# A change to a kernel

A Trainium2 kernel in raw Bass. Each change is traced through the code before it is run; then its result is given, and at the end why.

## The inputs

From the reference program:

~~~python
D_MODEL = 1024
BATCH = 1
SEQ = 512
DEPTH = 2
CHUNK = 64
HEAD_DIM = 64
A_HEADS = 8
A_KV_HEADS = 2
A_GROUP = A_HEADS // A_KV_HEADS
A_WINDOW = 128
A_WIN_CHUNKS = A_WINDOW // CHUNK
A_Q = A_HEADS * HEAD_DIM
A_KV = A_KV_HEADS * HEAD_DIM
B_HEADS = 8
B_HEAD_SIZE = 64
B_DIM = B_HEADS * B_HEAD_SIZE
R_DECAY = 64
R_ICLR = 64
R_VRES = 32
R_GATE = 128
B_GN_EPS = 64e-5
B_IN = 3 * B_DIM + R_DECAY + R_ICLR + R_GATE
EVEN_IN = A_Q + 2 * A_KV + B_IN
EVEN_OUT = A_Q + B_DIM
C_HEADS = 8
C_QK_DIM = 64
C_V_DIM = 2 * C_QK_DIM
C_DIM = C_HEADS * C_V_DIM
C_QK_COLS = C_HEADS * 2 * C_QK_DIM
ODD_IN = 2 * C_QK_COLS + C_DIM
SUBLN_EPS = 1e-5
Q_BLOCK = 128
D_FF = 2816
CONV_W = 3
LN_EPS = 1e-5
DEEPNORM_ALPHA = (2.0 * DEPTH) ** 0.25
DEEPNORM_BETA = (8.0 * DEPTH) ** -0.25
N_EVEN = (DEPTH + 1) // 2
N_ODD = DEPTH // 2
NEG_INF = -1e30
kernel_name = 'hybrid_swa_rwkv7_diffattn_encoder'
~~~

The reference program's inputs, by name, type and shape:

~~~text
x: float32 [1, 512, 1024]
ln_g: float32 [2, 2, 1024]
ln_b: float32 [2, 2, 1024]
ev_w_in: float32 [1, 1024, 2560]
ev_sinks: float32 [1, 8]
ev_mu: float32 [1, 1792]
ev_w0: float32 [1, 512]
ev_w2: float32 [1, 64, 512]
ev_a0: float32 [1, 512]
ev_a2: float32 [1, 64, 512]
ev_g2: float32 [1, 128, 512]
ev_k_k: float32 [1, 512]
ev_k_a: float32 [1, 512]
ev_r_k: float32 [1, 8, 64]
ev_gn_g: float32 [1, 512]
ev_gn_b: float32 [1, 512]
ev_v0: float32 [0, 512]
ev_v1: float32 [0, 512, 32]
ev_v2: float32 [0, 32, 512]
ev_w_out: float32 [1, 1024, 1024]
od_w_in: float32 [1, 1024, 3072]
od_lam: float32 [1, 4, 64]
od_subln_g: float32 [1, 128]
od_w_out: float32 [1, 1024, 1024]
ffn_w_up: float32 [2, 1024, 5632]
ffn_conv_w: float32 [2, 3, 5632]
ffn_conv_b: float32 [2, 5632]
ffn_w_down: float32 [2, 2816, 1024]
~~~

## The kernel

This version passes the check below. Parts that the changes do not touch are left out, as marked.

~~~python
import math
from contextlib import ExitStack
import concourse.bass as bass
from concourse import mybir
ALU = mybir.AluOpType
ACT = mybir.ActivationFunctionType
F32 = mybir.dt.float32
F32R = mybir.dt.float32r
I32 = mybir.dt.int32
U8 = mybir.dt.uint8
AX_X = mybir.AxisListType.X
P = 128
SEQ = 512
NT = SEQ // P
D = 1024
KT = D // P
DEPTH = 2
HD = 64
HEADS = 8
# ... lines 20 to 24 left out
EVEN_IN = B0 + 3 * B_DIM + 256
MU_TILES = (EVEN_IN - B0) // P
C_QK = 1024
F = 2816
FT = F // P
ALPHA = (2.0 * DEPTH) ** 0.25
LN_EPS = 1e-5
GN_EPS = 64e-5
SUBLN_EPS = 1e-5
LAM_INIT = 0.8 - 0.6 * math.exp(-0.3)
# ... lines 35 to 37 left out
SLAB = 2048
COLS = SLAB // KT
ROWS = SLAB // D
W_IN0 = 0
W_OUT0 = W_IN0 + EVEN_IN // COLS
W_UP0 = W_OUT0 + KT // ROWS
W_DN0 = W_UP0 + FT
W_IN1 = W_DN0 + FT // ROWS
W_OUT1 = W_IN1 + 3 * C_QK // COLS
W_UP1 = W_OUT1 + KT // ROWS
W_DN1 = W_UP1 + FT
W_END = W_DN1 + FT // ROWS
# ... lines 50 to 52 left out
N_CHAN = 30
N_CONV = 4 * 2 * FT
CONV_HALF = N_CONV // 2
# ... lines 56 to 70 left out
                now.append((kind, (t - lag) // 4))
        steps.append(now)
    return steps
# ... lines 74 to 79 stand in the diff
    with ExitStack() as ctx:
        def sb(name, shape, dt=F32, where=ctx):
            return where.enter_context(nc.sbuf_tensor(name, shape, dt))
        def sem(name):
            return ctx.enter_context(nc.semaphore(name))
        bank_pair = [ctx.enter_context(nc.psum_tensor(f"bank_pair{i}", [P, 2, 512], F32)) for i in range(4)]
        bank = [bank_pair[i // 2][:, i % 2, :] for i in range(8)]
        x_tok = sb("x_tok", [P, NT, D])
        w_raw = sb("w_raw", [P, 2, SLAB])
        w_hi = sb("w_hi", [P, 2, SLAB], F32R)
        w_lo = sb("w_lo", [P, 2, SLAB], F32R)
        ident = sb("ident", [P, P])
# ... lines 92 to 96 left out
        chan = sb("chan", [P, N_CHAN])
        one_minus = sb("one_minus", [P, N_CHAN])
        conv = sb("conv", [P, DEPTH, N_CONV])
# ... lines 100 to 104 left out
        sub_g = sb("sub_g", [P, 1])
        half_neg = sb("half_neg", [P, HEADS])
        w0_row = sb("w0_row", [1, B_DIM])
        ones_row = sb("ones_row", [1, P])
        small = sb("small", [P, 160])
        with ExitStack() as xs:
            xt_hi = sb("xt_hi", [P, KT, SEQ], F32R, xs)
            xt_lo = sb("xt_lo", [P, KT, SEQ], F32R, xs)
        tok = sb("tok", [P, 4, NT, B_DIM])
        A_TOK, B_TOK, K_TOK, V_TOK = range(4)
        with ExitStack() as m0:
# ... lines 116 to 127 left out
            with ExitStack() as u:
                prow = sb("prow", [P, 5, P], F32, u)
# ... lines 130 to 165 left out
        with ExitStack() as m2:
# ... lines 167 to 170 left out
            yt1 = sb("yt1", [P, KT, SEQ], F32, m2)
# ... lines 172 to 181 left out
        rs = y_tok[0:HEADS, :]
        neg_max = small[:, 0:4].rearrange("p (b m) -> p b m", b=2)
        den = small[:, 4:8].rearrange("p (b m) -> p b m", b=2)
# ... lines 185 to 191 stand in the diff
        gn_v = small[:, 76:84]
        cn = small[:, 84:100].rearrange("p (j n) -> p j n", j=4)
        zsc = small[:, 100:112].rearrange("p (j n) -> p j n", j=4)
# ... lines 195 to 201 stand in the diff
        w_landed = [sem(f"w_landed{i}") for i in range(2)]
        hi_done = sem("hi_done")
        lo_done = sem("lo_done")
        half_slab = sem("half_slab")
        consts_pool = sem("consts_pool")
        consts_dve = sem("consts_dve")
# ... lines 208 to 210 left out
        xt_l = sem("xt_l")
        mixed = sem("mixed")
        tile0_free = sem("tile0_free")
# ... lines 214 to 242 left out
        yt_done = sem("yt_done")
        act_split_h = sem("act_split_h")
# ... lines 245 to 251 stand in the diff
        conv_d = sem("conv_d")
        silu_a = sem("silu_a")
        tile1_a = sem("tile1_a"); tile1_d = sem("tile1_d")
        dve_at = sem("dve_at")
# ... lines 256 to 263 left out
        def w_cols(t, n):
            return t[:, slot(n), :].rearrange("p (k c) -> p k c", k=KT)
        def w_pair(t, n):
            return t[:, slot(n), :].rearrange("p (u k c) -> p u k c", u=2, k=KT)
        def w_rows(t, n):
            return t[:, slot(n), :].rearrange("p (r c) -> p r c", r=ROWS)
        block = ctx.enter_context(nc.Block())
        @block.sync
        def _(sp):
            def load(n, first, dst, src, at=0):
                sp.dma_start(dst, src).then_inc(w_landed[slot(first)], 16)
            def raw_free(n, late=True):
                if late:
                    sp.wait_ge(lo_done, n - 1)
# ... lines 278 to 283 left out
            def rows_slab(base, w, n0, i, s):
                n = base + n0 + s
                sp.wait_ge(lo_done, n - 1 + 2 * i)
# ... lines 287 to 292 left out
            def up(base, w):
                wv = w.rearrange("(k p) c -> p k c", p=P)
                with sp.Fori(0, FT // 2) as i:
                    for s in range(2):
                        sp.wait_ge(lo_done, base + s - 1 + 2 * i)
                        for u in range(2):
                            sp.dma_start(w_pair(w_raw, base + s)[:, u], wv[:, :, bass.ds(i * 2 * P + s * P + u * F, P)]) \
                                .then_inc(w_landed[slot(base + s)], 16)
# ... lines 301 to 309 left out
            with sp.Fori(0, (W_OUT1 - W_IN1) // 2) as i:
                for s in range(2):
                    sp.wait_ge(lo_done, W_IN1 + s - 1 + 2 * i)
                    for h in range(2):
                        sp.dma_start(w_cols(w_raw, W_IN1 + s)[:, 4 * h:4 * h + 4, :],
                                     in1[:, 4 * h:4 * h + 4, bass.ds(i * 2 * COLS + s * COLS, COLS)]) \
                            .then_inc(w_landed[slot(W_IN1 + s)], 16)
            out_rows(W_OUT1, od_w_out[0])
            up(W_UP1, ffn_w_up[1])
            down(W_DN1, ffn_w_down[1])
            for n in range(NT):
                sp.wait_ge(ln_x, 3 * NT + n + 1)
                sp.dma_start(out[0, n * P:(n + 1) * P, :], x_tok[:, n, :]).then_inc(stored, 16)
            sp.wait_ge(stored, 16 * NT)
        @block.gpsimd
        def _(pool):
            at = [0]
            def link(ins):
                at[0] += 1
                ins.then_inc(pool_at, 1)
                pool.wait_ge(pool_at, at[0])
            def split(n, i=0):
                pool.wait_ge(hi_done, n + 1 + 2 * i)
                pool.tensor_tensor(w_lo[:, slot(n), :], w_raw[:, slot(n), :], w_hi[:, slot(n), :].bitcast(F32),
# ... lines 334 to 346 stand in the diff
            pool.memset(pairsel[:], 0.0).then_inc(pool_at, 1)
            at[0] = 4
            pool.wait_ge(pool_at, 4)
            pool.affine_select(out=ident[:], in_=ident[:], compare_op=ALU.not_equal, fill=1.0, base=0,
                               pattern=[[-1, P]], channel_multiplier=1).then_inc(consts_pool, 1)
            pool.iota(iota_i[:, 0, :], [[-1, 4 * P]], base=3 * P, channel_multiplier=1).then_inc(consts_pool, 1)
            pool.iota(iota_i[:, 1, 0:P], [[1, P]], base=0, channel_multiplier=-1).then_inc(consts_pool, 1)
            pool.iota(iota_i[:, 2, 0:P], [[1, P]], base=0, channel_multiplier=0).then_inc(consts_pool, 1)
            pool.iota(iota_i[:, 3, 0:P], [[0, P]], base=0, channel_multiplier=1).then_inc(consts_pool, 1)
            link(pool.affine_select(out=headsel[:], in_=headsel[:], compare_op=ALU.is_ge, fill=0.0, base=0,
                                    pattern=[[P, B_TILES], [-HD, HEADS]], channel_multiplier=1))
            pool.affine_select(out=headsel[:], in_=headsel[:], compare_op=ALU.is_ge, fill=0.0, base=HD - 1,
                               pattern=[[-P, B_TILES], [HD, HEADS]], channel_multiplier=-1).then_inc(consts_pool, 1)
            link(pool.affine_select(out=headsel_t[:], in_=headsel_t[:], compare_op=ALU.is_ge, fill=0.0, base=0,
                                    pattern=[[P, B_TILES], [1, P]], channel_multiplier=-HD))
            pool.affine_select(out=headsel_t[:], in_=headsel_t[:], compare_op=ALU.is_ge, fill=0.0, base=HD - 1,
# ... lines 363 to 366 left out
            pool.memset(half_neg[:], -0.5).then_inc(consts_pool, 1)
# ... lines 368 to 370 left out
            for n in range(W_UP0):
                split(n)
                if n == W_OUT0 + 1:
# ... lines 374 to 377 left out
                    for c in range(NT):
# ... lines 379 to 381 left out
                        pool.tensor_tensor(gn_v, gn_v, half_neg[:], ALU.pow).then_inc(gn_pool, 1)
# ... lines 383 to 385 left out
                        link(pool.tensor_tensor(y_tok[:], y_tok[:], gn_gb[:, 0, :], ALU.mult))
                        link(pool.tensor_tensor(y_tok[:], y_tok[:], gn_gb[:, 1, :], ALU.add))
                        pool.wait_ge(gn_dve, 4 * c + 4)
                        pool.tensor_tensor(y_tok[:], y_tok[:], tok[:, V_TOK, c, :], ALU.add).then_inc(gn_pool, 1)
            split(W_UP0)
            split(W_UP0 + 1)
            norm_round(0)
            with pool.Fori(0, (W_IN1 + 1 - W_UP0 - 2) // 2) as i:
                split(W_UP0 + 2, i)
                split(W_UP0 + 3, i)
            split(W_IN1 + 1)
            norm_round(1)
            with pool.Fori(0, (W_OUT1 - W_IN1 - 2) // 2) as i:
                split(W_IN1 + 2, i)
                split(W_IN1 + 3, i)
            split(W_OUT1)
            split(W_OUT1 + 1)
            for g in range(C_ITEMS // 4):
                pool.wait_ge(c_sq, 3 * g + 3)
                pool.tensor_tensor(rms, rms, half_neg[:, 0:4], ALU.pow).then_inc(c_rms, 1)
            for n in range(W_OUT1 + 2, W_UP1 + 2):
                split(n)
            norm_round(2)
            with pool.Fori(0, (W_END - W_UP1 - 3) // 2) as i:
                split(W_UP1 + 2, i)
                split(W_UP1 + 3, i)
            split(W_END - 1)
            norm_round(3)
        @block.scalar
        def _(act):
            at = [0]
            def link(ins):
                at[0] += 1
                ins.then_inc(act_at, 1)
                act.wait_ge(act_at, at[0])
            def split(n, i=0, first=False):
                act.wait_ge(w_landed[slot(n)], 32 * (n // 2 + 1) + 32 * i)
# ... lines 423 to 434 stand in the diff
            def attention(items, banks, tiles, s_max, s_exp, s_t, s_tout, scores, probs, negs, dens, pt, sink, target, scale):
                for now in attention_steps(items):
                    for kind, i in now:
                        if kind == "S":
                            act.wait_ge(s_max, i + 1)
                            width = tiles(i)
                            for m in range(2):
                                ins = act.activation(probs(i, m, width), scores(i, m, width), ACT.Exp,
                                                     bias=negs(i)[:, m:m + 1], accum_out=dens(i)[:, m:m + 1])
# ... lines 444 to 447 left out
                        elif kind in "TY":
# ... lines 449 to 454 left out
                            else:
# ... lines 456 to 458 left out
                                else:
                                    act.activation(target(i), src, ACT.Copy, scale=scale).then_inc(s_tout, 1)
            act.nop().then_inc(tile1_a, 4)
            for n in range(NT):
                act.dma_start(x_tok[:, n, :], x[0, n * P:(n + 1) * P, :]).then_inc(x_in[n], 16)
            rows = [(0, R_MU, ev_mu[0].rearrange("(t p) -> t p", p=P)),
# ... lines 465 to 468 left out
                    (0, N_CHAN, od_subln_g)]
            for k, r0, src in rows:
                act.dma_start(prow[r0:r0 + src.shape[0], k, :], src).then_inc(par_rows, 16)
            n_rows = len(rows)
            for l in range(DEPTH):
                src = ffn_conv_w[l].rearrange("w (t p) -> (w t) p", p=P)
                act.dma_start(prow[0:CONV_HALF, 1 + 2 * l, :], src[0:CONV_HALF]).then_inc(par_rows, 16)
                act.dma_start(prow[0:3 * 2 * FT - CONV_HALF, 2 + 2 * l, :], src[CONV_HALF:3 * 2 * FT]).then_inc(par_rows, 16)
                act.dma_start(prow[3 * 2 * FT - CONV_HALF:CONV_HALF, 2 + 2 * l, :],
# ... lines 478 to 484 left out
            act.dma_start(lam_in[:], od_lam[0].partition_broadcast(P)).then_inc(par_rows, 16)
            n_rows += 6
# ... lines 487 to 494 stand in the diff
            def mix_target(t):
                if t == 0:
# ... lines 497 to 503 left out
            act.wait_ge(consts_dve, 3)
            for s in range(W_OUT0):
                for c in range(2):
                    t = 2 * s + c
                    if t < MIX_COUNT:
                        act.wait_ge(half_slab, t + 1)
                        r = mix_row(t)
                        act.activation(mix_target(t), bank[t % 4][:], ACT.Copy, scale=one_minus[:, r:r + 1]).then_inc(mixed, 1)
                split(s + 2)
                if s == 1:
                    act.wait_ge(tile0_free, 4 + 2)
# ... lines 515 to 529 left out
            for j in range(B_TILES):
                act.wait_ge(centred, 3 * j + 3)
                act.activation(eneg[:, j], epos[:, j, :, 1:P + 1], ACT.Exp, scale=-1.0).then_inc(act_at, 1)
                at[0] += 1
                act.wait_ge(act_at, at[0])
# ... lines 535 to 541 left out
            def rw_step(n, step, h):
# ... lines 543 to 547 left out
                elif step[0] == "P":
                    dst, src = pp[:, h], bank[4 * h + 1][:].rearrange("p (a c) -> p a c", a=4)
                elif step == "HG":
# ... lines 551 to 563 left out
                    if step == "P6" and n > 0:
                        gn_transposed(n - 1)
            gn_transposed(NT - 1)
# ... lines 567 to 575 stand in the diff
                with act.Fori(0, FT // 2) as i:
                    for s in range(2):
                        for u, buf in enumerate((cu, cg)):
                            act.wait_ge(half_slab, 2 * (base + s) + u + 1 + 4 * i)
                            act.wait_ge(conv_d, layer * 5 * FT + 5 * s + 5 + 10 * i)
                            act.activation(buf[:, s, :], bank[2 * s + u][:], ACT.Identity,
                                           bias=cw[:, 3, u, bass.ds(2 * i + s, 1)],
                                           scale=cw[:, 2, u, bass.ds(2 * i + s, 1)]).then_inc(conv_a, 1)
                        split(base + 2 + s, i)
                        act.wait_ge(conv_d, 10 + layer * 5 * FT + 5 * s + 4 + 10 * i)
                        act.activation(cg[:, s, :], cg[:, s, :], ACT.Silu).then_inc(silu_a, 1)
                n_down = FT // ROWS - (2 if last else 0)
# ... lines 588 to 597 stand in the diff
                    split(W_IN1 + 2 + s, i)
            with act.Fori(0, 2) as i:
                for s in range(2):
                    for c in range(2):
                        act.wait_ge(half_slab, 2 * W_IN1 + 8 + 2 * s + c + 1 + 4 * i)
                        act.activation(kc[:, bass.ds(4 * i + 2 * s + c, 1), :].rearrange("p o t -> p (o t)"),
                                       bank[2 * s + c][:], ACT.Copy).then_inc(tile1_a, 1)
                    split(W_IN1 + 6 + s, i)
            with act.Fori(0, 2) as i:
                for s in range(2):
                    split(W_IN1 + 10 + s, i)
            attention(C_ITEMS, C_BANKS, lambda i: P * (i // 8 + 1), c_max, c_exp, c_t, c_tout,
                      lambda i, m, w: bank[(i % 2) * 2 + m][:, 0:w], lambda i, m, w: sc[:, i % 2, m, 0:w],
                      lambda i: neg_max[:, i % 2, :],
# ... lines 612 to 620 stand in the diff
                pe.matmul(psum, hi, rhi, start=start, stop=False)
                pe.matmul(psum, hi, rlo, start=False, stop=False)
                return pe.matmul(psum, lo, rhi, start=False, stop=stop)
            def x_transposed(r):
                for n in range(NT):
                    if r == 0:
                        pe.wait_ge(x_in[n], 16)
                    else:
                        pe.wait_ge(ln_x, (r - 1) * NT + n + 1)
                    for h in range(2):
                        for k in range(4):
# ... lines 632 to 638 stand in the diff
                    ins = three(psum, hi[:, k, c * P:(c + 1) * P], lo[:, k, c * P:(c + 1) * P], xt_hi[:, k, :],
                                xt_lo[:, k, :], k == 0, k == KT - 1)
# ... lines 641 to 657 stand in the diff
            def attention(items, banks, tiles, s_s, s_read, per, bias, s_p, s_t, s_tout, s_v, s_yout, s_y, score, probs, value, y):
                for now in attention_steps(items):
                    for kind, i in now:
                        nb = tiles(i) if kind in "STV" else 4
                        if kind == "S":
                            if i >= 2:
                                pe.wait_ge(s_read, per * (i - 1))
                            for m in range(2):
                                q, k = score(i, m)
                                ins = pe.matmul(bank[(i % 2) * 2 + m][:, 0:nb * P], q, k, start=True, stop=bias is None)
                            if bias is not None:
                                for m in range(2):
                                    ins = pe.matmul(bank[(i % 2) * 2 + m][:, 0:nb * P], *bias(i), start=False, stop=True)
                            ins.then_inc(s_s, 1)
                        elif kind in "TY":
# ... lines 673 to 677 left out
                            for b, blk in enumerate(blocks):
                                ins = pe.transpose(bank[4 + use % 2][:, b * P:(b + 1) * P], blk, ident[:])
                            ins.then_inc(s_t, 1)
                        elif kind == "V":
                            pe.wait_ge(s_tout, banks[("T", i)] + 1)
                            if i % 4 == 0 and i >= 8:
                                pe.wait_ge(s_yout, i // 4 - 1)
                            for dst, terms in value(i):
                                for b, (p, v) in enumerate(terms):
# ... lines 687 to 701 stand in the diff
                        t = 2 * s + c
                        pe.wait_ge(tile0_free, t + 1 + 4 * i)
                        column_tile(s, c, bank[t][:])
            pe.wait_ge(tile0_free, 24)
            for n in range(NT):
                ins = pe.transpose(bank[0][:, n * P:(n + 1) * P], va_ch[:, n * P:(n + 1) * P], ident[:])
            ins.then_inc(va_ps, 1)
            pe.wait_ge(va_out, 1)
            def a_score(i, m):
                n, j = i // 4, i % 4
                lo = max(n - 1, 0) * P
                return (qa[m * HD:(m + 1) * HD, j, n * P:(n + 1) * P],
                        kdup[m * HD:(m + 1) * HD, j // 2, lo:(n + 1) * P])
# ... lines 715 to 835 left out
            def gn_transposes(n):
                pe.wait_ge(gn_pool, 3 * (n + 1))
                for j in range(B_TILES):
                    ins = pe.transpose(bank[3][:, j * P:(j + 1) * P], y_tok[:, j * P:(j + 1) * P], ident[:])
# ... lines 840 to 848 left out
                pe.matmul(bank[4 + j][:], g2[:, j * P:(j + 1) * P], gate_in[:], start=True, stop=True).then_inc(gate_ps, 1)
            gn_transposes(NT - 1)
            pe.wait_ge(gated, B_TILES)
# ... lines 852 to 859 stand in the diff
                            pe.wait_ge(conv_d, layer * 5 * FT + 5 * s + 3 + u + 10 * i)
                            for k in range(KT):
# ... lines 862 to 867 stand in the diff
                with pe.Fori(0, (FT // ROWS - 3) // 2) as i:
                    for s in range(2):
                        row_tiles(dn + 1 + s, i, act_hi, act_lo, False, False, f0 + ROWS * (1 + s))
                for s in (FT // ROWS - 2, FT // ROWS - 1):
# ... lines 872 to 879 stand in the diff
                            t = 2 * s + c
                            if part == 0:
                                pe.wait_ge(tile1_d, t + 1 + 4 * i)
                            elif t == 0:
                                pe.wait_ge(tile1_d, 12)
# ... lines 885 to 887 left out
                            column_tile(W_IN1 + s, c, bank[t][:])
            with pe.Fori(0, 2) as i:
                for s in range(2):
                    n = W_IN1 + 8 + s
                    pe.wait_ge(lo_done, n + 1 + 2 * i)
                    pe.wait_ge(tile1_d, 10 + 2 * s + 4 * i)
                    hi, lo = w_cols(w_hi, n), w_cols(w_lo, n)
                    for t in range(NT):
                        dst = bank[4 + 2 * s + t // 2][:, (t % 2) * COLS:(t % 2 + 1) * COLS]
                        for k in range(KT):
                            th, tl = xt_hi[:, k, t * P:(t + 1) * P], xt_lo[:, k, t * P:(t + 1) * P]
# ... lines 899 to 901 left out
                        if t % 2:
                            ins.then_inc(half_slab, 1)
            pe.wait_ge(tile1_d, 20)
# ... lines 905 to 917 left out
            out_projection(W_OUT1, yt_hi1, yt_lo1, KT + FT)
            x_transposed(3)
            mlp(W_UP1, 1, 2 * KT + FT)
        @block.vector
        def _(dve):
            at = [0]
            def link(ins):
# ... lines 925 to 961 stand in the diff
                dve.tensor_copy(hi[:, s, :], src).then_inc(act_split_h, 1)
                dve.wait_ge(act_split_h, f + 1 + 2 * i)
                dve.tensor_tensor(lo[:, s, :], src, hi[:, s, :].bitcast(F32), ALU.subtract).then_inc(act_split, 1)
            def attention(items, scores, dist, s_s, s_bias, s_max, s_exp, prev, sink, slope, s_v, finish_item, finish_group):
                for now in attention_steps(items):
                    for kind, i in now:
                        if kind == "S":
                            dve.wait_ge(s_s, i + 1)
                            if sink:
                                if i >= 3:
                                    dve.wait_ge(prev, transposed_banks(items)[("T", i - 3)] + 1)
                                for m in range(2):
                                    o, d, b = scores(i, m)
                                    dve.scalar_tensor_tensor(out=o, in0=d, scalar=-SLOPES[slope(i, m)], in1=b,
                                                             op0=ALU.mult, op1=ALU.add).then_inc(s_bias, 1)
# ... lines 977 to 996 left out
            dve.nop().then_inc(tile0_free, 4)
            dve.nop().then_inc(conv_d, 10)
            dve.nop().then_inc(tile1_d, 4)
# ... lines 1000 to 1012 left out
            link(dve.tensor_tensor(mask_t[:, 0, :], iota_i[:, 2, 0:P], iota_i[:, 3, 0:P], ALU.bitwise_xor))
            for k in range(LEVELS + 1):
# ... lines 1015 to 1025 stand in the diff
            dve.wait_ge(squashed, 1)
# ... lines 1027 to 1033 stand in the diff
                if t == 1:
                    return gate_in[:]
                j, which = (t - 2) % 4, (t - 2) // 4
# ... lines 1037 to 1039 left out
            for t in range(MIX_COUNT):
                dve.wait_ge(mixed, t + 1)
                o, r = mix_target(t), mix_row(t)
                dve.scalar_tensor_tensor(out=o[:, 1:SEQ], in0=bank[t % 4][:, 0:SEQ - 1], scalar=chan[:, r:r + 1],
                                         in1=o[:, 1:SEQ], op0=ALU.mult, op1=ALU.add).then_inc(tile0_free, 1)
            for t in range(MIX_COUNT, MIX_COUNT + 4):
                dve.wait_ge(half_slab, t + 1)
                dve.tensor_scalar(qa[:, t - MIX_COUNT, :], bank[t % 4][:], HD ** -0.5, None, ALU.mult).then_inc(tile0_free, 1)
            dve.wait_ge(half_slab, 19)
# ... lines 1049 to 1051 left out
            ins.then_inc(tile0_free, 1)
            dve.wait_ge(half_slab, 20)
            dve.tensor_copy(va_ch[:], bank[3][:]).then_inc(tile0_free, 1)
# ... lines 1055 to 1078 left out
            for j in range(B_TILES):
# ... lines 1080 to 1084 left out
                dve.tensor_tensor(epos[:, j, :, 1:P + 1], ls, cn[:, j, :].unsqueeze(2).to_broadcast([P, NT, P]),
                                  ALU.subtract).then_inc(centred, 1)
            dve.tensor_tensor(zsc, cn[:, :, 0:NT - 1], cn[:, :, 1:NT], ALU.add).then_inc(centred, 1)
# ... lines 1088 to 1156 left out
            def group_norm(n, part):
# ... lines 1158 to 1166 left out
                elif part == 1:
                    dve.wait_ge(gn_pool, 3 * n + 1)
                    link(dve.tensor_reduce(gn_v, s8, AX_X, ALU.add))
                    dve.tensor_scalar(gn_v, gn_v, 1.0 / HD, GN_EPS, ALU.mult, ALU.add).then_inc(gn_dve, 1)
# ... lines 1171 to 1189 left out
            def out_projection(base, yt, hi, lo, f0):
                dve.wait_ge(gated, B_TILES) if f0 == 0 else None
                for f in range(KT):
                    row_tile(yt[:, f, :], hi, lo, f0 + f, 0, f % 2, 2 * base + f - 1 if f >= 2 else None)
            def mlp(base, layer, f0):
                cw = conv[:, layer, :].rearrange("p (w u f) -> p w u f", w=4, u=2)
                with dve.Fori(0, FT // 2) as i:
                    for s in range(2):
                        done = 10 + layer * 5 * FT + 5 * s
                        for w, back in ((1, 1), (0, 2)):
                            for u, buf in enumerate((cu, cg)):
                                if w == 1:
                                    dve.wait_ge(conv_a, layer * 2 * FT + 2 * s + u + 1 + 4 * i)
                                else:
                                    dve.wait_ge(conv_d, done + u + 1 + 10 * i)
                                dve.scalar_tensor_tensor(out=buf[:, s, back:SEQ], in0=bank[2 * s + u][:, 0:SEQ - back],
                                                         scalar=cw[:, w, u, bass.ds(2 * i + s, 1)], in1=buf[:, s, back:SEQ],
                                                         op0=ALU.mult, op1=ALU.add).then_inc(conv_d, 1)
                        dve.wait_ge(silu_a, layer * FT + s + 1 + 2 * i)
                        dve.tensor_tensor(act_t[:, bass.ds(2 * i + s, 1), :].rearrange("p o t -> p (o t)"), cu[:, s, :],
                                          cg[:, s, :], ALU.mult).then_inc(conv_d, 1)
                for f in range(2):
                    dve.wait_ge(conv_d, 10 + (layer + 1) * 5 * FT)
                    row_tile(act_t[:, f, :], act_hi, act_lo, f0 + f, 0, f, None)
                with dve.Fori(0, FT // 2 - 1) as i:
                    for s in range(2):
                        src = act_t[:, bass.ds(2 * i + 2 + s, 1), :].rearrange("p o t -> p (o t)")
# ... lines 1217 to 1226 stand in the diff
                    dve.tensor_scalar(qc[:, bass.ds(4 * i + t, 1), :].rearrange("p o t -> p (o t)"), bank[t][:],
                                      HD ** -0.5, None, ALU.mult).then_inc(tile1_d, 1)
            with dve.Fori(0, 2) as i:
                for s in range(2):
                    for u in range(2):
                        dve.wait_ge(half_slab, 2 * W_IN1 + 16 + 2 * s + u + 1 + 4 * i)
                        dve.tensor_copy(vc[:, 2 * u:2 * u + 2, bass.ds(2 * COLS * i + COLS * s, COLS)],
                                        bank[4 + 2 * s + u][:].rearrange("p (n c) -> p n c", n=2)).then_inc(tile1_d, 1)
            for h in range(HEADS):
                ins = dve.tensor_scalar(slope_id[:, h, :], ident[:], -SLOPES[h], None, ALU.mult)
# ... lines 1237 to 1239 left out
            def c_item(i):
# ... lines 1241 to 1246 left out
                dve.scalar_tensor_tensor(out=pc[:, i % 2, 0:w], in0=sc[:, i % 2, 0, 0:w], scalar=den[:, i % 2, 0:1],
                                         in1=sc[:, i % 2, 1, 0:w], op0=ALU.mult, op1=ALU.add).then_inc(c_p, 1)
            def c_group(g):
# ... lines 1250 to 1256 left out
                dve.tensor_reduce(rms, ysq[:].rearrange("p (h c) -> p h c", h=4), AX_X, ALU.add).then_inc(c_sq, 1)
                dve.wait_ge(c_sq, 3 * g + 2)
                dve.tensor_scalar(rms, rms, 1.0 / P, SUBLN_EPS, ALU.mult, ALU.add).then_inc(c_sq, 1)
                dve.wait_ge(c_rms, g + 1)
                dve.tensor_tensor(y4, y4, rms.unsqueeze(2).to_broadcast([P, 4, P]), ALU.mult).then_inc(c_y, 1)
            attention(C_ITEMS, c_scores, None, c_s, None, c_max, c_exp, None, False, None, c_v,
                      c_item, c_group)
# ... lines 1264 to 1270 stand in the diff
_INS = ['x', 'ln_g', 'ln_b', 'ev_w_in', 'ev_sinks', 'ev_mu', 'ev_w0', 'ev_w2', 'ev_a0', 'ev_a2', 'ev_g2', 'ev_k_k', 'ev_k_a',
        'ev_r_k', 'ev_gn_g', 'ev_gn_b', 'ev_w_out', 'od_w_in', 'od_lam', 'od_subln_g', 'od_w_out',
        'ffn_w_up', 'ffn_conv_w', 'ffn_conv_b', 'ffn_w_down']
_OUTS = [((1, SEQ, D), 'float32')]
def kernel(**inputs):
# ... lines 1276 to 1285 left out
    for i, (shape, dtype) in enumerate(_OUTS):
# ... lines 1287 to 1291 left out
~~~

## The check

Each version is built for the chip and then run in the instruction-level simulator with its race detector on. The run must end, and the outputs must be finite and agree with the reference within bounds. A version can fail by a data race, a semaphore race, a deadlock, NaN or inf, wrong values, a read of memory that it has not written, or a refusal by the build. The simulator fills memory that was never written with NaN and refuses most reads of bytes that still belong to an earlier tile.

## Change 1, to the kernel above

~~~diff
--- before.py
+++ after.py
@@ -74,6 +74,9 @@
 def transposed_banks(items):
     order = [s for now in attention_steps(items) for s in now if s[0] in "TY"]
     return {s: n for n, s in enumerate(order)}
+def staggered(stages):
+    return [(stage, t - k) for t in range(NT + len(stages) - 1) for k, stage in reversed(list(enumerate(stages)))
+            if 0 <= t - k < NT]
 def encoder(nc, x, ln_g, ln_b, ev_w_in, ev_sinks, ev_mu, ev_w0, ev_w2, ev_a0, ev_a2, ev_g2, ev_k_k, ev_k_a,
             ev_r_k, ev_gn_g, ev_gn_b, ev_w_out, od_w_in, od_lam, od_subln_g, od_w_out,
             ffn_w_up, ffn_conv_w, ffn_conv_b, ffn_w_down, out):
@@ -185,7 +188,8 @@
         sink_e = small[:, 8:12].rearrange("p (b m) -> p b m", b=2)
         rden = small[:, 12:28].rearrange("p (b h) -> p b h", b=2)
         rms = small[:, 28:32]
-        bn = small[:, 32:56].rearrange("p (b s) -> p b s", b=4)[:, 0:4, :]
+        neg_mean = small[:, 32:36]
+        shift = small[:, 36:40]
         mv = small[:, 56:64].rearrange("p (n s) -> p n s", n=4)
         rstd = small[:, 64:68]
         gn_m = small[:, 68:76]
@@ -195,7 +199,7 @@
         bonus = small[:, 112:144].rearrange("p (n h) -> p n h", n=4)
         lam_s = small[:, 144:148]
         maxes = small[:, 148:150]
-        bn2 = sb("bn2", [P, 2, 6])
+        bn2 = sb("bn2", [P, 2, 2, 6])
         par_rows = sem("par_rows")
         par_gn = sem("par_gn")
         x_in = [sem(f"x_in{n}") for n in range(NT)]
@@ -245,7 +249,9 @@
         act_split = sem("act_split")
         ln_sum = sem("ln_sum")
         ln_rstd = sem("ln_rstd")
+        ln_norm = sem("ln_norm")
         ln_mul = sem("ln_mul")
+        acc_tile = sem("acc_tile")
         ln_x = sem("ln_x")
         gb_in = [sem(f"gb_in{i}") for i in range(4)]
         conv_a = sem("conv_a")
@@ -334,13 +340,17 @@
                                    ALU.subtract).then_inc(lo_done, 1)
             def norm_round(l):
                 gb = (ln_gb0, ln_gbf, ln_gb1, ln_gbf)[l]
-                for n in range(NT):
-                    pool.wait_ge(ln_sum, 3 * (l * NT + n + 1))
-                    pool.tensor_tensor(rstd[:, n:n + 1], mv[:, n, 1:2], half_neg[:, 0:1], ALU.pow).then_inc(ln_rstd, 1)
-                pool.wait_ge(gb_in[l], 32)
-                for n in range(NT):
-                    pool.wait_ge(ln_mul, 2 * (l * NT + n + 1))
-                    pool.tensor_tensor(x_tok[:, n, :], x_tok[:, n, :], gb[:, 1, :], ALU.add).then_inc(ln_x, 1)
+                for stage, n in staggered(("scale", "add")):
+                    if stage == "scale":
+                        pool.wait_ge(ln_sum, 2 * (l * NT + n + 1))
+                        link(pool.tensor_tensor(rstd[:, n:n + 1], mv[:, n, 1:2], half_neg[:, 0:1], ALU.pow))
+                        pool.tensor_tensor(shift[:, n:n + 1], neg_mean[:, n:n + 1], rstd[:, n:n + 1], ALU.mult) \
+                            .then_inc(ln_rstd, 1)
+                    else:
+                        if n == 0:
+                            pool.wait_ge(gb_in[l], 32)
+                        pool.wait_ge(ln_mul, l * NT + n + 1)
+                        pool.tensor_tensor(x_tok[:, n, :], x_tok[:, n, :], gb[:, 1, :], ALU.add).then_inc(ln_x, 1)
             pool.memset(ident[:], 0.0).then_inc(pool_at, 1)
             pool.memset(headsel[:], 1.0).then_inc(pool_at, 1)
             pool.memset(headsel_t[:], 1.0).then_inc(pool_at, 1)
@@ -423,12 +433,20 @@
                 if not first:
                     act.wait_ge(half_slab, 2 * (n - 1) + 4 * i)
                 act.activation(w_hi[:, slot(n), :], w_raw[:, slot(n), :], ACT.Copy).then_inc(hi_done, 1)
-            def x_transposed(r):
-                for n in range(NT):
+            def x_high(r, n):
+                if True:
                     for h in range(2):
                         act.wait_ge(xt_ps, 8 * r + 2 * n + h + 1)
                         act.activation(xt_hi[:, 4 * h:4 * h + 4, n * P:(n + 1) * P],
                                        bank[2 * n + h].rearrange("p (k t) -> p k t", k=4), ACT.Copy).then_inc(xt_h, 1)
+            def norm(l):
+                for stage, n in staggered(("normalise", "transposed", "high")):
+                    if stage == "normalise":
+                        act.wait_ge(ln_rstd, l * NT + n + 1)
+                        act.activation(x_tok[:, n, :], x_tok[:, n, :], ACT.Identity, bias=shift[:, n:n + 1],
+                                       scale=rstd[:, n:n + 1]).then_inc(ln_norm, 1)
+                    elif stage == "high" and l < 3:
+                        x_high(l + 1, n)
             def load_gb(l, gb):
                 act.dma_start(gb[:, 0, :], ln_g[l // 2, l % 2, :].partition_broadcast(P)).then_inc(gb_in[l], 16)
                 act.dma_start(gb[:, 1, :], ln_b[l // 2, l % 2, :].partition_broadcast(P)).then_inc(gb_in[l], 16)
@@ -487,8 +505,10 @@
             assert n_rows == N_PARAM_DMAS
             act.dma_start(gn_gb[:, 0, :], ev_gn_g[0].partition_broadcast(P)).then_inc(par_gn, 16)
             act.dma_start(gn_gb[:, 1, :], ev_gn_b[0].partition_broadcast(P)).then_inc(par_gn, 16)
-            split(0, first=True)
-            x_transposed(0)
+            for n in range(NT):
+                x_high(0, n)
+                if n == 1:
+                    split(0, first=True)
             split(1, first=True)
             act.wait_ge(consts_dve, 2)
             act.activation(lam_s[:, 2:4], lam_s[:, 0:2], ACT.Exp).then_inc(squashed, 1)
@@ -567,9 +587,10 @@
             load_gb(0, ln_gb0)
             def out_projection(base):
                 for s in range(KT // ROWS):
-                    split(base + s + 2)
+                    split(base + s + 2) if s < KT // ROWS - 1 else None
             out_projection(W_OUT0)
-            x_transposed(1)
+            norm(0)
+            split(W_UP0 + 1)
             load_gb(1, ln_gbf)
             def mlp(base, layer, last):
                 cw = conv[:, layer, :].rearrange("p (w u f) -> p w u f", w=4, u=2)
@@ -588,10 +609,11 @@
                 with act.Fori(0, n_down // 2) as i:
                     split(base + FT + 2, i)
                     split(base + FT + 3, i)
-                if n_down % 2:
+                if n_down % 2 and last:
                     split(base + FT + 2 + n_down - 1)
             mlp(W_UP0, 0, False)
-            x_transposed(2)
+            norm(1)
+            split(W_IN1 + 1)
             load_gb(2, ln_gb1)
             with act.Fori(0, 2) as i:
                 for s in range(2):
@@ -612,9 +634,11 @@
                       lambda i: den[:, i % 2, :], ptc, False,
                       lambda g: yt1[:, 4 * (g % 2):4 * (g % 2) + 4, (g // 2) * P:(g // 2 + 1) * P], sub_g[:, 0:1])
             out_projection(W_OUT1)
-            x_transposed(3)
+            norm(2)
+            split(W_UP1 + 1)
             load_gb(3, ln_gbf)
             mlp(W_UP1, 1, True)
+            norm(3)
         @block.tensor
         def _(pe):
             def three(psum, hi, lo, rhi, rlo, start, stop):
@@ -632,7 +656,21 @@
                             c = 4 * h + k
                             ins = pe.transpose(bank[2 * n + h][:, k * P:(k + 1) * P], x_tok[:, n, c * P:(c + 1) * P], ident[:])
                         ins.then_inc(xt_ps, 1)
-                pe.wait_ge(xt_l, 8 * (r + 1))
+            def first_slab(n, r, width, columns):
+                hi, lo = columns(w_hi, n), columns(w_lo, n)
+                pe.wait_ge(lo_done, n + 1)
+                for t in range(NT):
+                    pe.wait_ge(xt_l, 8 * r + 2 * (t + 1))
+                    for c in range(2):
+                        if t == 0:
+                            width(c)
+                        for k in range(KT):
+                            cols = (hi[:, c, k, :], lo[:, c, k, :]) if columns is w_pair else \
+                                (hi[:, k, c * P:(c + 1) * P], lo[:, k, c * P:(c + 1) * P])
+                            ins = three(bank[c][:, t * P:(t + 1) * P], *cols, xt_hi[:, k, t * P:(t + 1) * P],
+                                        xt_lo[:, k, t * P:(t + 1) * P], k == 0, k == KT - 1)
+                        if t == NT - 1:
+                            ins.then_inc(half_slab, 1)
             def column_tile(n, c, psum):
                 hi, lo = w_cols(w_hi, n), w_cols(w_lo, n)
                 for k in range(KT):
@@ -641,17 +679,21 @@
                 ins.then_inc(half_slab, 1)
             def row_tiles(n, i, hi, lo, first, last, f0, used=True):
                 pe.wait_ge(lo_done, n + 1 + 2 * i)
-                for r in range(ROWS):
-                    pe.wait_ge(act_split, f0 + r + 1 + 2 * ROWS * i)
-                    s = r
+                order = [(r, t) for t in range(NT) for r in range(ROWS)] if last else \
+                    [(r, t) for r in range(ROWS) for t in range(NT)]
+                for r, t in order:
+                    if t == 0:
+                        pe.wait_ge(act_split, f0 + r + 1 + 2 * ROWS * i)
                     wh, wl = w_rows(w_hi, n)[:, r, :], w_rows(w_lo, n)[:, r, :]
-                    for t in range(NT):
-                        ah, al = hi[:, s, t * P:(t + 1) * P], lo[:, s, t * P:(t + 1) * P]
-                        for q, (a, w) in enumerate(((ah, wh), (ah, wl), (al, wh))):
-                            for h in range(2):
-                                ins = pe.matmul(bank[2 * t + h][:], a, w[:, h * 512:(h + 1) * 512],
-                                                start=first and r == 0 and q == 0, stop=last and r == ROWS - 1 and q == 2)
-                    ins.then_inc(half_slab, 1)
+                    ah, al = hi[:, r, t * P:(t + 1) * P], lo[:, r, t * P:(t + 1) * P]
+                    for q, (a, w) in enumerate(((ah, wh), (ah, wl), (al, wh))):
+                        for h in range(2):
+                            ins = pe.matmul(bank[2 * t + h][:], a, w[:, h * 512:(h + 1) * 512],
+                                            start=first and r == 0 and q == 0, stop=last and r == ROWS - 1 and q == 2)
+                    if t == NT - 1:
+                        ins.then_inc(half_slab, 1)
+                    elif last and r == ROWS - 1:
+                        ins.then_inc(acc_tile, 1)
             def out_projection(base, hi, lo, f0):
                 for s in range(KT // ROWS):
                     row_tiles(base + s, 0, hi, lo, s == 0, s == KT // ROWS - 1, f0 + ROWS * s)
@@ -687,15 +729,19 @@
                                     ins = pe.matmul(bank[6 + i // 4 % 2][:, dst], p, v, start=b == 0, stop=b == len(terms) - 1)
                             ins.then_inc(s_v, 1)
             pe.wait_ge(consts_pool, 1)
+            x_transposed(0)
+            first_slab(0, 0, lambda c: pe.wait_ge(tile0_free, c + 1), w_cols)
             pe.wait_ge(par_rows, 16 * N_PARAM_DMAS)
-            pe.transpose(bank[0][:, 0:N_CHAN + 1], prow[0:N_CHAN + 1, 0, :], ident[0:N_CHAN + 1, 0:N_CHAN + 1])
+            pe.transpose(bank[6][:, 0:N_CHAN + 1], prow[0:N_CHAN + 1, 0, :], ident[0:N_CHAN + 1, 0:N_CHAN + 1])
             for q in range(4):
-                ins = pe.transpose(bank[1][:, q * CONV_HALF:(q + 1) * CONV_HALF], prow[0:CONV_HALF, 1 + q, :],
+                ins = pe.transpose(bank[7][:, q * CONV_HALF:(q + 1) * CONV_HALF], prow[0:CONV_HALF, 1 + q, :],
                                    ident[0:CONV_HALF, 0:CONV_HALF])
             ins.then_inc(par_ps, 1)
-            pe.wait_ge(consts_dve, 1)
-            x_transposed(0)
-            with pe.Fori(0, W_OUT0 // 2) as i:
+            pe.wait_ge(lo_done, 2)
+            for c in range(2):
+                pe.wait_ge(tile0_free, 3 + c)
+                column_tile(1, c, bank[2 + c])
+            with pe.Fori(1, W_OUT0 // 2) as i:
                 for s in range(2):
                     pe.wait_ge(lo_done, s + 1 + 2 * i)
                     for c in range(2):
@@ -852,8 +898,9 @@
             out_projection(W_OUT0, yt_hi0, yt_lo0, 0)
             x_transposed(1)
             def mlp(base, layer, f0):
-                with pe.Fori(0, FT // 2) as i:
-                    for s in range(2):
+                first_slab(base, 2 * layer + 1, lambda u: pe.wait_ge(conv_d, layer * 5 * FT + 3 + u), w_pair)
+                def up_tiles(s, i):
+                    if True:
                         pe.wait_ge(lo_done, base + s + 1 + 2 * i)
                         hi, lo = w_pair(w_hi, base + s), w_pair(w_lo, base + s)
                         for u in range(2):
@@ -862,6 +909,10 @@
                                 ins = three(bank[2 * s + u][:], hi[:, u, k, :], lo[:, u, k, :], xt_hi[:, k, :],
                                             xt_lo[:, k, :], k == 0, k == KT - 1)
                             ins.then_inc(half_slab, 1)
+                up_tiles(1, 0)
+                with pe.Fori(1, FT // 2) as i:
+                    for s in range(2):
+                        up_tiles(s, i)
                 dn = base + FT
                 pe.wait_ge(conv_d, 10 + (layer + 1) * 5 * FT)
                 row_tiles(dn, 0, act_hi, act_lo, True, False, f0)
@@ -872,8 +923,13 @@
                     row_tiles(dn + s, 0, act_hi, act_lo, False, s == FT // ROWS - 1, f0 + ROWS * s)
             mlp(W_UP0, 0, KT)
             x_transposed(2)
+            first_slab(W_IN1, 2, lambda c: pe.wait_ge(tile1_d, c + 1), w_cols)
+            pe.wait_ge(lo_done, W_IN1 + 2)
+            for c in range(2):
+                pe.wait_ge(tile1_d, 3 + c)
+                column_tile(W_IN1 + 1, c, bank[2 + c])
             for part in range(2):
-                with pe.Fori(0, 2) as i:
+                with pe.Fori(1 - part, 2) as i:
                     for s in range(2):
                         pe.wait_ge(lo_done, W_IN1 + 4 * part + s + 1 + 2 * i)
                         for c in range(2):
@@ -925,37 +981,41 @@
                 at[0] += 1
                 ins.then_inc(dve_at, 1)
                 dve.wait_ge(dve_at, at[0])
-            def x_transposed(r):
-                for n in range(NT):
+            def x_low(r, n):
+                if True:
                     for h in range(2):
                         dve.wait_ge(xt_h, 8 * r + 2 * n + h + 1)
                         view = (slice(None), slice(4 * h, 4 * h + 4), slice(n * P, (n + 1) * P))
                         dve.tensor_tensor(xt_lo[view], bank[2 * n + h].rearrange("p (k t) -> p k t", k=4),
                                           xt_hi[view].bitcast(F32), ALU.subtract).then_inc(xt_l, 1)
             def norm(l):
-                dve.wait_ge(half_slab, 2 * (W_UP0, W_IN1, W_UP1, W_END)[l])
                 gb = (ln_gb0, ln_gbf, ln_gb1, ln_gbf)[l]
-                for n in range(NT):
-                    for h in range(2):
-                        xs = x_tok[:, n, h * 512:(h + 1) * 512]
-                        link(dve.scalar_tensor_tensor(out=xs, in0=xs, scalar=ALPHA, in1=bank[2 * n + h][:],
-                                                      op0=ALU.mult, op1=ALU.add))
-                        ins = dve.bn_stats(bn2[:, h, :], xs)
-                        if h == 0:
-                            ins.then_inc(dve_at, 1)
-                            at[0] += 1
+                for stage, n in staggered(("statistics", "gain", "low")):
+                    if stage == "statistics":
+                        if n < NT - 1:
+                            dve.wait_ge(acc_tile, (NT - 1) * l + n + 1)
                         else:
-                            link(ins)
-                    dve.bn_aggr(mv[:, n, :], bn2[:]).then_inc(ln_sum, 1)
-                    dve.wait_ge(ln_sum, 3 * (l * NT + n) + 1)
-                    dve.tensor_scalar(mv[:, n, 1:2], mv[:, n, 1:2], LN_EPS, None, ALU.add).then_inc(ln_sum, 2)
-                dve.wait_ge(gb_in[l], 32)
-                for n in range(NT):
-                    dve.wait_ge(ln_rstd, l * NT + n + 1)
-                    dve.tensor_scalar(x_tok[:, n, :], x_tok[:, n, :], mv[:, n, 0:1], rstd[:, n:n + 1],
-                                      ALU.subtract, ALU.mult).then_inc(ln_mul, 1)
-                    dve.wait_ge(ln_mul, 2 * (l * NT + n) + 1)
-                    dve.tensor_tensor(x_tok[:, n, :], x_tok[:, n, :], gb[:, 0, :], ALU.mult).then_inc(ln_mul, 1)
+                            dve.wait_ge(half_slab, 2 * (W_UP0, W_IN1, W_UP1, W_END)[l])
+                        for h in range(2):
+                            xs = x_tok[:, n, h * 512:(h + 1) * 512]
+                            link(dve.scalar_tensor_tensor(out=xs, in0=xs, scalar=ALPHA, in1=bank[2 * n + h][:],
+                                                          op0=ALU.mult, op1=ALU.add))
+                            ins = dve.bn_stats(bn2[:, n % 2, h, :], xs)
+                            if h == 0:
+                                ins.then_inc(dve_at, 1)
+                                at[0] += 1
+                            else:
+                                link(ins)
+                        link(dve.bn_aggr(mv[:, n, :], bn2[:, n % 2]))
+                        dve.tensor_scalar(neg_mean[:, n:n + 1], mv[:, n, 0:1], -1.0, None, ALU.mult).then_inc(ln_sum, 1)
+                        dve.tensor_scalar(mv[:, n, 1:2], mv[:, n, 1:2], LN_EPS, None, ALU.add).then_inc(ln_sum, 1)
+                    elif stage == "gain":
+                        if n == 0:
+                            dve.wait_ge(gb_in[l], 32)
+                        dve.wait_ge(ln_norm, l * NT + n + 1)
+                        dve.tensor_tensor(x_tok[:, n, :], x_tok[:, n, :], gb[:, 0, :], ALU.mult).then_inc(ln_mul, 1)
+                    elif l < 3:
+                        x_low(l + 1, n)
             def row_tile(src, hi, lo, f, i, s, used):
                 if used is not None:
                     dve.wait_ge(half_slab, used)
@@ -1015,11 +1075,13 @@
                 link(dve.tensor_scalar(mask_t[:, 1, :], mask_t[:, 0, :], k, None, ALU.logical_shift_right))
                 link(dve.scalar_tensor_tensor(out=merge[:, k, :], in0=mask_t[:, 1, :], scalar=1.0, in1=tri4[:, 0, :],
                                               op0=ALU.is_equal, op1=ALU.mult))
+            for n in range(NT):
+                x_low(0, n)
             dve.wait_ge(par_ps, 1)
-            link(dve.tensor_copy(chan[:], bank[0][:, 0:N_CHAN]))
+            link(dve.tensor_copy(chan[:], bank[6][:, 0:N_CHAN]))
             link(dve.tensor_scalar(one_minus[:], chan[:], -1.0, 1.0, ALU.mult, ALU.add))
-            link(dve.tensor_scalar(sub_g[:], bank[0][:, N_CHAN:N_CHAN + 1], 1.0 - LAM_INIT, None, ALU.mult))
-            dve.tensor_copy(conv[:].rearrange("p l c -> p (l c)"), bank[1][:, 0:DEPTH * N_CONV]).then_inc(consts_dve, 1)
+            link(dve.tensor_scalar(sub_g[:], bank[6][:, N_CHAN:N_CHAN + 1], 1.0 - LAM_INIT, None, ALU.mult))
+            dve.tensor_copy(conv[:].rearrange("p l c -> p (l c)"), bank[7][:, 0:DEPTH * N_CONV]).then_inc(consts_dve, 1)
             lam = lam_in[:].rearrange("p (a b) d -> p a b d", b=2)
             link(dve.tensor_tensor(lam_in[:, 0:4:2, :], lam[:, :, 0, :], lam[:, :, 1, :], ALU.mult))
             dve.tensor_reduce(lam_s[:, 0:2], lam_in[:, 0:4:2, :], AX_X, ALU.add).then_inc(consts_dve, 1)
@@ -1027,7 +1089,6 @@
             link(dve.memset(lam_c[:, 0:1], 1.0))
             dve.scalar_tensor_tensor(out=lam_c[:, 1:2], in0=lam_s[:, 3:4], scalar=-LAM_INIT, in1=lam_s[:, 2:3],
                                      op0=ALU.add, op1=ALU.subtract).then_inc(consts_dve, 1)
-            x_transposed(0)
             def mix_target(t):
                 if t == 0:
                     return wa[:]
@@ -1217,10 +1278,8 @@
                         row_tile(src, act_hi, act_lo, f0 + 2 + s, i, s, 2 * (base + FT) + s + 1 + 2 * i)
             out_projection(W_OUT0, yt0, yt_hi0, yt_lo0, 0)
             norm(0)
-            x_transposed(1)
             mlp(W_UP0, 0, KT)
             norm(1)
-            x_transposed(2)
             with dve.Fori(0, 2) as i:
                 for t in range(4):
                     dve.wait_ge(half_slab, 2 * W_IN1 + t + 1 + 4 * i)
@@ -1264,7 +1323,6 @@
             dve.wait_ge(c_tout, len(C_BANKS))
             out_projection(W_OUT1, yt1, yt_hi1, yt_lo1, KT + FT)
             norm(2)
-            x_transposed(3)
             mlp(W_UP1, 1, 2 * KT + FT)
             norm(3)
 N_PARAM_DMAS = 18
~~~

### Trace

1. The hunks, in order.
 - `staggered(stages)`: a new scheduling helper over NT = 4 tiles.
 - `small`: `bn` goes; `neg_mean` (32:36) and `shift` (36:40) come. `bn2` grows to [P,2,2,6]. New semaphores are `ln_norm` and `acc_tile`.
 - Pool `norm_round`: scale and add stages, touching `ln_sum`, `rstd`, `shift`, `ln_rstd`, `ln_mul`, `ln_x`.
 - ACT: `x_high`, and a new `norm(l)` normalising `x_tok` in place. `split(0)` moves, the last split of `out_projection` is dropped, `n_down % 2` now also needs `last`, and `split(W_UP0 + 1)`, `split(W_IN1 + 1)`, `split(W_UP1 + 1)` follow `norm(0..2)`.
 - PE: the closing `xt_l` wait goes; `first_slab` writes banks 0 and 1; `row_tiles` reorders its last slab and increments `acc_tile`; parameter transposes move to banks 6 and 7; loops are peeled.
 - DVE: `x_low`, a staggered `norm`, parameter reads from banks 6 and 7, and the separate `x_transposed` calls removed.

2. Constants. SLAB = 2048, so COLS = 256 and ROWS = 2. `split(s + 2)` runs for `s in range(W_OUT0)`. W_UP0 = W_OUT0 + 4, W_DN0 = W_UP0 + 22, W_IN1 = W_DN0 + 11. With EVEN_IN = 2560 (`A_Q` 512, two `A_KV` of 128, `B_IN` 1792), W_OUT0 = 10, W_UP0 = 14 and W_IN1 = 47.

3. Start-up. PE transposes x into banks 2n+h, then `first_slab(0, 0, ...)` waits `lo_done` 1. ACT does `x_high(0, 0)`, `x_high(0, 1)`, then `split(0, first=True)`, then tiles 2 and 3, then `split(1, first=True)`. Could PE and ACT block each other? No: all four transpose groups are issued before PE waits for `lo_done`, and DVE's `x_low(0, n)` precedes `dve.wait_ge(par_ps, 1)`.

4. Does `first_slab` overwrite banks 0 and 1 while the transposed tile is still being read there? For t = 0 it waits `xt_l` 8r + 2. DVE's second `xt_l` follows both reads of tile 0, and each `x_low` follows `xt_h`, so ACT's reads are covered too. The remaining tiles lie in banks 2 to 7. At t = 3 the wait is 8r + 8, so the peeled tile into banks 2 and 3 and the parameter transposes into 6 and 7 follow every read. Each `start` clears only has-written bits for the bank, not data, as the Trainium skill's PSUM page states; each group of 128 columns finishes before the next starts, so finished sums survive.

5. Does the removed `consts_dve` wait expose the parameter banks? The printed projection loop writes banks 0 to 3 only, and `chan` and `conv` are now read from 6 and 7. The later `tile0_free` 24 wait needs DVE work placed after those reads. The call that first reuses 6 and 7 is left out, but every path through that wait is ordered.

6. `row_tiles` with `last`: the order is t outer, r inner. For t = 0, 1, 2 at r = 1 it increments `acc_tile`, three per round; DVE waits 3l + n + 1 for n < 3 and the `half_slab` total for n = 3. Both r still increment `half_slab` at t = 3, so two per slab remain. DVE reads banks 2n and 2n+1 while PE works on higher banks: no shared bank.

7. `ln_sum`: the two DVE increments per tile and Pool's wait 2(4l + n + 1) agree. `bn_aggr` is linked before `neg_mean` is formed. Pool links `rstd` before it reads it for `shift`. ACT computes x·rstd − mean·rstd, which is right. Next-round rewrites of `mv`, `neg_mean`, `rstd` and `shift` follow `ln_rstd`, `ln_norm` and DVE's wait on it. `bn2[:, n % 2]` is reused after a linked `bn_aggr`.

8. The staggered order within the round, by hand.
 - DVE: stat0, gain0, stat1, low0, gain1, stat2, low1, gain2, stat3, low2, gain3, low3.
 - Pool: scale0, add0, scale1, add1, scale2, add2, scale3, add3.
 - ACT: norm0, norm1, high0, norm2, high1, norm3, high2, high3.

 gain0 needs norm0, which needs scale0, which needs stat0. high0 needs add0, which needs gain0; low0 needs high0, which on ACT follows norm1, which needs stat1. Inside the round there is no cycle, provided every engine reaches it.

9. Does every engine reach it? ACT's hi splits before `norm(0)`: 0 and 1, then `split(s + 2)` for s = 0..9, giving 2..11. `out_projection(W_OUT0)` now does `split(base + s + 2) if s < KT // ROWS - 1 else None`, so s = 0, 1, 2 give 12, 13, 14. That is fifteen increments of `hi_done`. Split 15 is `split(W_UP0 + 1)`, placed after `norm(0)`.
 Pool's sequence is in lines the diff does not touch: after `for n in range(W_UP0)` come `split(W_UP0)`, `split(W_UP0 + 1)`, then `norm_round(0)`. Its split begins `pool.wait_ge(hi_done, n + 1 + 2 * i)`. For n = 15 this waits for 16, and `hi_done` stands at 15.

10. Can anything else supply the sixteenth increment? The printed increment is in ACT's `split`, and the sixteenth belongs to slab 15 by the numbering of every wait. ACT lines 515 to 529 and 535 to 563 are partly left out, but an extra split there would shift the index: the old `out_projection` had to end on slab 15 for `mlp` to continue with `split(base + 2 + s, i)` = 16. So none is hidden.
 ACT sits in `norm(0)` at `act.wait_ge(ln_rstd, l * NT + n + 1)` = 1. `ln_rstd` is incremented only by Pool's `shift` product inside `norm_round(0)`, behind Pool's wait. Each engine's own instruction stream holds the later work behind its wait, so neither wait is met.

11. The others follow. DVE finishes stat0 and stops in gain0 on `ln_norm` 1; PE finishes the projection and stops in `x_transposed(1)` on `ln_x` 1. The SP queue cannot help: slab 15's raw load is not what is missing. The same inversion recurs at `split(W_IN1 + 1)` before `norm_round(1)`, and in `range(W_OUT1 + 2, W_UP1 + 2)` before `norm_round(2)`.

12. Weighing. The start-up, PSUM reuse, statistics and new counts closed above. The cycle at the first layer norm is certain on every schedule: ACT needs Pool's `ln_rstd`, Pool needs ACT's split 15. No earlier fault was found in the printed lines. The forecast is a deadlock in round 0.

Verdict before the run: it deadlocks (chance of passing: 3 in 100).

### Result

The version deadlocked.

~~~text
DeadlockException: Deadlock detected!
simulate(): machine quiescent with 67 timeline(s) still parked — deadlock:
  core 0 I-1150: parked on SemWait { wait: SyncWait { sync_type: semaphore, id: 174, ant_name: Some("ln_rstd"), wait_mode: sem_ge_imm, wait_value: Some(1), wait_reg: None }, receive_overhead_ns: 8 }
  core 0 I-3961: parked on SemWait { wait: SyncWait { sync_type: semaphore, id: 178, ant_name: Some("ln_x"), wait_mode: sem_ge_imm, wait_value: Some(1), wait_reg: None }, receive_overhead_ns: 29 }
[cut]
~~~

## Trying a fix

Steps 9 to 11 found this: ACT is parked on `ln_rstd` 1 and PE on `ln_x` 1, with Pool short of `hi_done` 16; the rest is cut. Pool must take slabs 15, 48 and 64 after `norm_round(0)`, `(1)` and `(2)`, matching ACT.

~~~diff
--- before.py
+++ after.py
@@ -399,11 +399,11 @@
                         pool.tensor_tensor(y_tok[:], y_tok[:], tok[:, V_TOK, c, :], ALU.add).then_inc(gn_pool, 1)
             split(W_UP0)
+            norm_round(0)
             split(W_UP0 + 1)
-            norm_round(0)
             with pool.Fori(0, (W_IN1 + 1 - W_UP0 - 2) // 2) as i:
                 split(W_UP0 + 2, i)
                 split(W_UP0 + 3, i)
+            norm_round(1)
             split(W_IN1 + 1)
-            norm_round(1)
             with pool.Fori(0, (W_OUT1 - W_IN1 - 2) // 2) as i:
                 split(W_IN1 + 2, i)
@@ -414,7 +414,8 @@
                 pool.wait_ge(c_sq, 3 * g + 3)
                 pool.tensor_tensor(rms, rms, half_neg[:, 0:4], ALU.pow).then_inc(c_rms, 1)
-            for n in range(W_OUT1 + 2, W_UP1 + 2):
+            for n in range(W_OUT1 + 2, W_UP1 + 1):
                 split(n)
             norm_round(2)
+            split(W_UP1 + 1)
             with pool.Fori(0, (W_END - W_UP1 - 3) // 2) as i:
                 split(W_UP1 + 2, i)
~~~

Pool now splits slabs 14, 47 and 63 before the first three rounds and 15, 48 and 64 after them, in ACT's order. PE's `first_slab` needs only the earlier slab of each pair, so no new wait closes a cycle. Slab order and every `lo_done` total stay as they were. The last round already has all splits before it. The remaining risk is a race or a wrong value in the later rounds, which the deadlock kept from running. Chance of passing: 86 in 100.

The patched version passed the check.

The run confirms that no cycle is left in the simulator; the patched version was not run on a chip. The patch cures the fault and gives up no part of the change, and Pool takes the second slab's low part after the norm. The try's "Pool must take slabs" holds only if ACT's new order stays: by the same waits, moving ACT's three splits back ahead of its `norm` calls would also remove the cycle, though that was not run. No hunk was run alone.

## Why change 1 failed

The rule comes from the code: each engine's queue stops at its own unmet wait, so two engines that exchange results both ways have to take the shared steps in compatible orders. Before the change ACT split slab 15 in `out_projection(W_OUT0)`, ahead of its `x_transposed(1)`, and had no wait on `ln_rstd`, so Pool's order was met. A chip would hang too.

The trace in hindsight. Steps 9 and 10 hold and decided it, the second by closing off a hidden sixteenth increment through the slab numbering, since lines between are left out. Step 5 closed the reuse of banks 6 and 7 partly on left-out lines; the patched version keeps those lines and passed. The later inversions that step 11 named were not reached in the failing version; the patched version changes Pool's order there too, so no run shows them separately. The pass supports the counts of steps 6 to 8 in the simulator only.

To carry over. When a producer's step moves behind a wait on one engine, count that semaphore up to the new wait and check that the consuming engine's order does not place its own wait for the moved step ahead of what the producer now waits for. Here that meant counting ACT's `hi_done` against Pool's splits before each `norm_round`.
